# A change to a kernel

A Trainium2 kernel in raw Bass. Each change is traced through the code before it is run; then its result is given, and at the end why.

## The inputs

From the reference program:

~~~python
D_MODEL = 1024
BATCH = 1
SEQ = 1024
DEPTH = 1
PLE_DIM = 256
EPS = 1e-6
GLA_HEADS = 4
GLA_DK = 64
GLA_DV = 128
GLA_RANK = 16
GLA_TAU = 16.0
GLA_CHUNK = 64
GLA_WIDTH = GLA_HEADS * GLA_DV
NSA_HEADS = 8
NSA_KV_HEADS = 2
NSA_GROUP = NSA_HEADS // NSA_KV_HEADS
NSA_DH = 64
NSA_WIDTH = NSA_HEADS * NSA_DH
NSA_KVW = NSA_KV_HEADS * NSA_DH
CMP_LEN = 32
CMP_STRIDE = 16
CMP_HIDDEN = 2 * NSA_DH
SLC_BLOCK = 64
SLC_TOPN = 16
WINDOW = 512
Q_BLOCK = 128
N_BRANCH = 3
ROPE_THETA = 500000.0
ROPE_DIM = NSA_DH // 4
MIX_WIDTH = GLA_WIDTH + NSA_WIDTH
SPLIT_SIZES = [
    GLA_HEADS * GLA_DK,
    GLA_HEADS * GLA_DK,
    GLA_WIDTH,
    GLA_RANK,
    GLA_WIDTH,
    NSA_WIDTH,
    NSA_KVW, NSA_KVW,
    NSA_KVW, NSA_KVW,
    NSA_KVW, NSA_KVW,
    NSA_HEADS * N_BRANCH,
    NSA_WIDTH,
]
IN_WIDTH = int(sum(SPLIT_SIZES))
SPLIT_POINTS = [int(v) for v in np.cumsum(SPLIT_SIZES)[:-1]]
kernel_name = "hymba_gla_nsa_sandwich_ple"
_drawn_inputs = setup_inputs
def setup_inputs(seed: int = 0) -> dict:
    key = jax.random.key(seed)
    ks = jax.random.split(key, 24)
    f32 = jnp.float32
    def nrm(k, shape, scale):
        return jax.random.normal(k, shape, f32) * scale
    def gain(k, shape):
        return 1.0 + 0.01 * jax.random.normal(k, shape, f32)
    L = DEPTH
    return {
        "x": nrm(ks[0], (BATCH, SEQ, D_MODEL), 1.0),
        "p": nrm(ks[1], (DEPTH, BATCH, SEQ, PLE_DIM), 1.0),
        "pre_norm": gain(ks[2], (L, D_MODEL)),
        "w_in": nrm(ks[3], (L, D_MODEL, IN_WIDTH), D_MODEL ** -0.5),
        "gla_a_up": nrm(ks[4], (L, GLA_RANK, GLA_HEADS * GLA_DK), GLA_RANK ** -0.5),
        "gla_a_bias": nrm(ks[5], (L, GLA_HEADS * GLA_DK), 0.1),
        "gla_out_norm": gain(ks[6], (L, GLA_DV)),
        "cmp_pos_k": nrm(ks[7], (L, CMP_LEN, NSA_DH), 0.02),
        "cmp_w1_k": nrm(ks[8], (L, CMP_LEN * NSA_DH, CMP_HIDDEN), (CMP_LEN * NSA_DH) ** -0.5),
        "cmp_w2_k": nrm(ks[9], (L, CMP_HIDDEN, NSA_DH), CMP_HIDDEN ** -0.5),
        "cmp_pos_v": nrm(ks[10], (L, CMP_LEN, NSA_DH), 0.02),
        "cmp_w1_v": nrm(ks[11], (L, CMP_LEN * NSA_DH, CMP_HIDDEN), (CMP_LEN * NSA_DH) ** -0.5),
        "cmp_w2_v": nrm(ks[12], (L, CMP_HIDDEN, NSA_DH), CMP_HIDDEN ** -0.5),
        "w_out": nrm(ks[13], (L, MIX_WIDTH, D_MODEL), MIX_WIDTH ** -0.5),
        "post_norm": gain(ks[14], (L, D_MODEL)),
        "ple_proj": nrm(ks[15], (L, PLE_DIM, D_MODEL), PLE_DIM ** -0.5),
        "ple_gate": nrm(ks[16], (L, D_MODEL, D_MODEL), D_MODEL ** -0.5),
        "ple_norm": gain(ks[17], (L, D_MODEL)),
    }
def setup_inputs(seed=0):
    import zlib
    import numpy as np
    out = dict(_drawn_inputs(seed))
    spreads = {}
    factors = {'pre_norm': 4.432,
     'gla_out_norm': 46.924,
     'cmp_pos_k': 90.107,
     'cmp_pos_v': 157.159,
     'post_norm': 124.55,
     'ple_norm': 200.0,
     'gla_a_bias': 2.776}
    for name, (base, spread) in spreads.items():
        noise = np.random.default_rng([zlib.crc32(name.encode()), seed]).standard_normal(out[name].shape)
        drawn = base * np.exp(spread * noise) if base else spread * noise
        out[name] = __import__('jax').numpy.asarray(drawn.astype(out[name].dtype))
    for name, factor in factors.items():
        out[name] = (out[name] * factor).astype(out[name].dtype)
    return out
~~~

## The kernel

This version passes the check below. Parts that the changes do not touch are left out, as marked.

~~~python
from contextlib import ExitStack
import numpy as np
import concourse.bass as bass
from concourse import mybir
F32 = mybir.dt.float32
F32R = mybir.dt.float32r
BF16 = mybir.dt.bfloat16
U16 = mybir.dt.uint16
U32 = mybir.dt.uint32
ALU = mybir.AluOpType
ACT = mybir.ActivationFunctionType
FREE = mybir.AxisListType.X
P = 128
SEQ, DM = 1024, 1024
NT = SEQ // P
KD = DM // P
EPS = 1e-6
GH, GDK, GDV, RANK = 4, 64, 128, 16
# ... lines 19 to 32 left out
RROWS = 112
# ... lines 34 to 41 left out
def shape_constants():
# ... lines 43 to 69 left out
    for n, z in enumerate(LEVELS):
        g[:, n] = (j // z == t // z) & (j % z < z // 2) & (t % z >= z // 2)
    return c, m, g.reshape(P, -1)
def chunk_plan():
    return [("ag", True, KD, 6, 304), ("gqk", True, KD, 8, 512), ("gv", False, KD, 8, 512),
            ("kv3", False, KD, 8, 512), ("nq", False, KD, 8, 512), ("gz", False, KD, 8, 512),
            ("nzA", True, KD, 4, 512), ("nzB", True, KD, 4, 512),
            ("woA", False, 2 * KD, 8, 512), ("woB", False, 2 * KD, 8, 512),
            ("pgA", False, 2 * KD, 8, 512), ("ppA", False, 2 * (PLE // P), 8, 512),
            ("pgB", False, 2 * KD, 8, 512), ("ppB", False, 2 * (PLE // P), 8, 512)]
def build_program(nc, a):
    chunks = chunk_plan()
    cidx = {c[0]: i for i, c in enumerate(chunks)}
    piece0 = [sum(c[2] for c in chunks[:i]) for i in range(len(chunks) + 1)]
    bank0 = [sum(c[3] for c in chunks[:i]) for i in range(len(chunks) + 1)]
    RAW, SPLIT = 3, 3
# ... lines 86 to 88 left out
    def region(kb):
        at = used[0]
        used[0] += int(kb * 1024)
        return at
    def sb(name, shape, dt, at):
        return nc.alloc_sbuf_tensor_at(name, shape, dt, offset=at)
# ... lines 95 to 97 left out
    R4 = region(22)
# ... lines 99 to 105 left out
    Wh = sb("w_hi", [P, SPLIT, 512], F32R, R2 + 6144)
    Wl = sb("w_lo", [P, SPLIT, 512], F32R, R2 + 12288)
    GQK = sb("gla_qkT", [P, 4, SEQ], F32, R3)
    GV = sb("gla_v", [P, NT, 512], F32, R3 + 16384)
    KSW = sb("rot_keys", [P, NT, 4, DH], F32, R4)
    AG = sb("gate_rank_T", [P, SEQ], F32, R4 + 8192)
    RT = sb("inv_rms_rows", [P, SEQ], F32, R4 + 4096)
    RTZ = sb("inv_rms_rows_again", [P, SEQ], F32, R4 + 16384)
# ... lines 114 to 116 left out
    AGW = sb("rank_w_lo48_hi", [P, KD, RROWS + 256], F32R, R3)
    AGL = sb("rank_w_lo256", [P, KD, 256], F32R, R3 + 11776)
    PW = sb("pos_products", [P, 16, P], F32, R3 + 20480)
    PS_ = sb("pos_sums", [P, 2, P], F32, R3 + 28672)
    SG = sb("sigmoid_tmp", [P, 4, 512], F32, R4 + 8192)
# ... lines 122 to 132 left out
    def sm(name, shape, dt=F32, size=4):
# ... lines 134 to 136 left out
        at = small[0]
        small[0] += (n + 31) // 32 * 32
        assert small[0] <= R8 + int(7.9 * 1024)
        return sb(name, shape, dt, at)
# ... lines 141 to 143 left out
    st2 = sm("stats_gated", [P, 3, 8])
# ... lines 145 to 152 left out
    SU = sm("exp_sum", [P, 4 * 48])
# ... lines 154 to 160 left out
    HCT = sb("cmp_hT", [P, 2, 128], F32, R4)
    SC = sb("cmp_sig", [P, 2, P], F32, R4 + 1024)
    rrow = nc.dram_tensor("inv_rms_row", [1, SEQ], F32, kind="Internal").ap()
    GAU = sb("gla_a_up", [P, 256], F32, R4 + 20480)
    GGN = sb("gla_gain", [P, GDV], F32, R4 + 21504)
    GBI = sb("gla_bias", [P, 2], F32, R4 + 22016)
# ... lines 167 to 169 left out
    GB = sb("gla_b", [P, 2, SEQ], F32, R4 + 12288)
    XB = [sb(f"gla_x{i}", [P, 2, SEQ], F32, at) for i, at in enumerate((R7, R7 + 8192, R6))]
    ATT = sb("gla_att", [P, NT, GH, P], F32, R6 + 16384)
    GM = sb("gla_masks", [P, len(LEVELS), P], F32, R4 + 8192)
    DG = sb("gla_diag", [P, NT, GH], F32, R4 + 20480)
    GBL = sb("gla_decay_last", [P, 2, NT], F32, R4 + 22432)
    KTN = sb("gla_k_dec_tok", [P, NT, 256], F32, R7 + 8192)
    GS = sb("gla_state", [P, NT - 1, 2, P], F32, R4 + 12288)
# ... lines 178 to 183 left out
    PWN = sb("p_win", [P, 2, GRP, WT * P], F32, R4)
    PCM = sb("p_cmp", [P, 2, GRP, 64], F32, R4 + 20480)
# ... lines 186 to 200 left out
    MIX = sb("mixed", [P, NT, DM], F32, R3)
    GPO = sb("post_gain", [P, DM], F32, R4)
    GPL = sb("ple_gain", [P, DM], F32, R4 + 4096)
    TMP = sb("out_tmp", [P, 3, DM], F32, R4 + 8192)
    HTh = sb("hT_hi", [P, KD, SEQ], F32R, R1)
    HTl = sb("hT_lo", [P, KD, SEQ], F32R, R6)
    GATE = sb("ple_gate_e", [P, NT, DM], F32, R3)
# ... lines 208 to 213 stand in the diff
    PSUM = ctx.enter_context(nc.psum_tensor("psum", [P, 8, 512], F32))
    def bank(i):
        return PSUM[:, i, :]
    def sem(name):
        return ctx.enter_context(nc.semaphore(name))
    s_const = sem("const_in")
    s_small = sem("small_in")
# ... lines 221 to 239 left out
    s_xhi = sem("xT_hi_made")
    s_xlo = sem("xT_lo_made")
    s_raw = [sem(f"w_raw_in{i}") for i in range(RAW)]
    s_whi = sem("w_hi_made")
    s_wlo = sem("w_lo_made")
# ... lines 245 to 324 left out
    s_nlo = sem("nsaT_lo")
    s_hss = sem("mix_sumsq")
    s_hr = sem("mix_rms")
    s_hh = sem("h_made")
    s_htr = sem("h_turned")
    s_hhi = sem("hT_hi_made")
    s_hlo = sem("hT_lo_made")
    s_ptr = sem("p_turned")
# ... lines 333 to 338 stand in the diff
    s_tss = sem("last_sumsq")
    s_tr = sem("last_rms")
    s_to = sem("last_normed")
    s_ty = sem("last_gained")
    s_tf = sem("last_tile_made")
    s_oh = sem("h_stored")
    s_acc = sem("out_added")
    s_out = sem("out_stored")
    plain = {"gv", "nq", "woA", "woB"}
    wide = {"woA", "woB", "pgA", "pgB", "ppA", "ppB"}
    def reader(c, b):
        name = chunks[c][0]
        if name in plain:
            return "A" if b % 2 == 0 else "D"
        return "A" if name in ("pgA", "pgB") else "D"
    order = [(c, b) for c in range(len(chunks)) for b in range(chunks[c][3])]
# ... lines 355 to 362 left out
    def wait_chunk_read(eng, c):
        last = {reader(c, b): b for b in range(chunks[c][3])}
        for b in last.values():
            wait_read(eng, c, b)
    piece = [(c, k) for c in range(len(chunks)) for k in range(chunks[c][2])]
    def final_piece(c):
        return chunks[c][2] - (2 if chunks[c][0] in wide else 1)
    def place(c, b):
        col, t = divmod(b, 4)
        return t + 4 * (chunks[c][0][2] == "B"), slice(512 * col, 512 * col + 512)
    used_count = []
    for c, k in piece:
        used_count.append((used_count[-1] if used_count else 0) + (c > 0 and k < final_piece(c)))
    def wait_used(eng, i):
        c, k = piece[i]
        if k < final_piece(c):
            eng.wait_ge(s_wused, used_count[i])
        elif k == chunks[c][2] - 1:
            eng.wait_ge(s_bank, bank0[c + 1])
        else:
            eng.wait_ge(s_bank, bank0[c] + 4)
    def normed(t):
        return TMP[:, t]
    def w_hi(i):
        if i < KD:
# ... lines 388 to 400 stand in the diff
        return AGR[:, i] if i < KD else raw[:, i % RAW]
    def wait_loaded(eng, i):
        if i < KD:
            eng.wait_ge(s_ag[[lo <= i < hi for lo, hi in LOADS].index(True)], 48)
        else:
            eng.wait_ge(s_raw[i % RAW], 16 * ((i - KD) // RAW + 1))
    def turned_parts(u):
        lo, hi = GROUPS[min(u // 4, 2)]
        ks = [2 * (u % 4), 2 * (u % 4) + 1] if u < KD else [u - KD]
        return [(k, lo, hi, bank(3 + u % 5)[:, n * 256:n * 256 + (hi - lo) * P]) for n, k in enumerate(ks)]
# ... lines 411 to 413 left out
    def gla_out(t, h):
        at = t % 2 * 256 + h // 2 * P
        return bank(t // 2 * 2 + h % 2)[:, at:at + P]
# ... lines 417 to 426 left out
    EARLY = 4
# ... lines 428 to 438 left out
    for s, (kv, qt, br) in enumerate(steps):
# ... lines 440 to 443 left out
    for s_, (kv_, qt_, br_) in enumerate(steps):
# ... lines 445 to 473 left out
    def buffer_free(s):
        if s < 6:
            return 0
        late = EARLY <= s // 3 < EARLY + 2 and s % 3 == 1
        return first_unit[s - 5 + late]
# ... lines 479 to 487 left out
    def attention_timeline():
        ops, after = {}, {}
# ... lines 490 to 518 left out
        for u, (kind, _, half) in enumerate(stacks):
            before = [v for v in range(u) if stack_bank[v] == stack_bank[u]]
            late = 16 if u >= soon else 0
            ops["stack_turn", u] = "P", {"q": 600, "k": 600, "c": 450}[kind], late
# ... lines 523 to 527 left out
            ops["stack_hi", u] = "A", {"q": 1200, "k": 600, "c": 280}[kind], late
            after["stack_hi", u] = [("stack_turn", u)]
            ops["stack_lo", u] = "V", {"q": 1390, "k": 690, "c": 290}[kind], late
            after["stack_lo", u] = [("stack_hi", u)]
            if kind == "k":
                pair = stacks[u][1]
                n = 2 * half + pair
                ops["even_keys", n] = "S", 1350, late
                after["even_keys", n] = [("stack_lo", u)]
                ops["even_in", n] = f"even keys {n}", 2700, late
                after["even_in", n] = [("even_keys", n)]
                ops["odd_keys", n] = "S", 650, late
                after["odd_keys", n] = [("even_in", n)]
                ops["odd_in", n] = f"odd keys {n}", 2200, late
                after["odd_in", n] = [("odd_keys", n)]
        for s, step in enumerate(steps):
# ... lines 544 to 570 left out
        for u, (s, i) in enumerate(units):
            j = s // 3
            few = steps[s][2] == 0
            if not few:
                ops["scale", u] = "G", 1038, s
                after["scale", u] = [("gates", s)]
            ops["turn", u] = "P", 380 if few else 600, s
            after["turn", u] = [("cscale", s) if few else ("scale", u), ("low", u - TRING), ("stack_lo", soon - 1)]
# ... lines 579 to 607 left out
        for n in range(2):
            ops["wo_load", n] = "S", 380, 60
            after["wo_load", n] = [("stack_turn", len(stacks) - 1)]
            ops["wo_in", n] = f"first output piece {n}", 2600, 60
# ... lines 612 to 618 left out
        kinds = ["z_turn", "z_hi", "z_lo", "wo_load", "wo_hi", "wo_lo", "wo_mm", "gla_rms", "gla_gate", "values", "half", "output", "gated", "low", "high", "turn", "gate", "gates", "cmax", "cexp", "csub", "cmask", "clow", "cscale", "scale",
# ... lines 620 to 624 left out
        after = {op: [d for d in after[op] if d in ops] for op in ops}
# ... lines 626 to 637 left out
        def lay(backwards, rank, weight):
# ... lines 639 to 644 left out
            while heads:
                best = None
                for kind, op in heads.items():
# ... lines 648 to 650 left out
                    at = max(free.get(eng, 0) - overlap.get(eng, 0), ready[op])
                    key = at + weight * rank[op], at
                    if best is None or key < best[0]:
                        best = key, kind
                (_, at), kind = best
                op = heads.pop(kind)
                eng = ops[op][0]
                free[eng] = end[op] = at + ops[op][1]
# ... lines 659 to 687 left out
    def _(sp):
# ... lines 689 to 693 left out
        def load_rank_pieces(n):
            lo, hi = LOADS[n]
            rows, w = slice(lo * P, hi * P), a["w_in"][0]
            for at, col, size in ((0, NG_, 32), (32, GA, RANK), (48, NKC, 256)):
                sp.dma_start(AGR[:, lo:hi, at:at + size],
                             w[rows, col:col + size].rearrange("(k p) c -> p k c", p=P)).then_inc(s_ag[n], 16)
        def load_piece(i):
            c, k = piece[i]
            name = chunks[c][0]
            if i >= KD + RAW:
                sp.wait_ge(s_wlo, i - RAW + 1)
# ... lines 705 to 709 left out
            if name[:2] in ("wo", "pg", "pp"):
                w = {"wo": a["w_out"], "pg": a["ple_gate"], "pp": a["ple_proj"]}[name[:2]][0]
# ... lines 712 to 739 left out
        sp.wait_ge(s_wlo, KD)
        for n, (w1, w2, pe) in enumerate((("cmp_w1_k", "cmp_w2_k", "cmp_pos_k"),
# ... lines 742 to 748 left out
        for i in range(KD + RAW, piece0[cidx["nzB"]] + RAW):
            load_piece(i)
            if i == piece0[cidx["gqk"]] + 6:
                sp.wait_ge(s_rt, 2)
                sp.dma_start(rrow, RT[0:1, :]).then_inc(s_rst, 16)
            if i == piece0[cidx["nzA"]] + 5:
# ... lines 755 to 757 left out
            if i == piece0[cidx["gv"]] + 4:
# ... lines 759 to 761 left out
        for kind, n in timeline:
            if kind == "load":
                load_piece(piece0[cidx["nzB"]] + n)
            elif kind == "wo_load":
                sp.wait_ge(s_qtr, len(stacks))
                load_piece(piece0[cidx["woA"]] + n)
            elif kind == "masks":
                sp.wait_ge(s_qtr, stacks.index(("q", 3, 0)) + 1)
                sp.dma_start(MK[:], a["masks"]).then_inc(s_mk, 16)
            elif kind == "even_keys":
                even_keys(n % 2, n // 2)
# ... lines 773 to 780 stand in the diff
            elif 0 < n <= NT:
                sp.dma_start(H[:, n - 1], a["x"][0, (n - 1) * P:n * P, :]).then_inc(s_h, 16)
            elif n == NT + 1:
                sp.dma_start(GPO[:], a["post_norm"][0].partition_broadcast(P)).then_inc(s_gn, 16)
                sp.dma_start(GPL[:], a["ple_norm"][0].partition_broadcast(P)).then_inc(s_gn, 16)
        for t in (4, 5):
            sp.wait_ge(s_hh, t + 1)
            sp.dma_start(a["out"][0, t * P:(t + 1) * P, :], H[:, t]).then_inc(s_oh, 16)
# ... lines 789 to 799 left out
    def _(pe):
        pe.wait_ge(s_const, 32)
        def turn_x(u):
            if u >= 5:
                pe.wait_ge(s_xlo, u - 4)
# ... lines 805 to 809 left out
        def project_rank(group, k):
            lo, hi = GROUPS[group]
            pe.wait_ge(s_wlo, k + 1)
            pe.wait_ge(s_xlo, 4 * group + k // 2 + 1 if group < 2 else 2 * KD)
# ... lines 814 to 822 left out
            for m in (1, 2):
                wh = AGW[:, k, RROWS + P * (m - 1):RROWS + P * m]
                wl = AGL[:, k, P * (m - 1):P * m]
                pe.matmul(out(m, P), wh, xh, start=first, stop=False)
                pe.matmul(out(m, P), wh, xl, start=False, stop=False)
                mm = pe.matmul(out(m, P), wl, xh, start=False, stop=last)
# ... lines 829 to 868 left out
        def project(name, tokens, ready=None, begin=0, first_order=None, between={}):
            c = cidx[name]
            _, moving, kt, banks, _ = chunks[c]
            cuts = [(m * P, (m + 1) * P) for m in range(4)]
            for k in range(kt):
                i = piece0[c] + k
                pe.wait_ge(s_wlo, i + 1)
                wh, wl = w_hi(i), w_lo(i)
                kk, col = divmod(k, 2) if name in wide else (k, 0)
                first, final = kk == 0, k >= final_piece(c)
                xh, xl = tokens(kk)
                for b in range(4 * col, 4 * col + 4) if name in wide else range(banks):
# ... lines 881 to 884 left out
                    elif first and c > 0 and b < chunks[c - 1][3]:
                        wait_read(pe, c - 1, b)
                    if moving:
                        lo, hi = cuts[b if name in gate_bank else b // 2]
                        ts = slice(0, 512) if name in gate_bank else slice(b % 2 * 512, b % 2 * 512 + 512)
                        ops = ((wh[:, lo:hi], xh[:, ts]), (wh[:, lo:hi], xl[:, ts]), (wl[:, lo:hi], xh[:, ts]))
                        out = bank(gate_bank[name][b] if name in gate_bank else b)[0:hi - lo, :]
                    else:
                        t = place(c, b)[0] if name in wide else b
                        ts = slice(t * P, t * P + P)
                        ops = ((xh[:, ts], wh), (xh[:, ts], wl), (xl[:, ts], wh))
                        out = bank(b)
                    for n, (lhs, rhs) in enumerate(ops):
# ... lines 898 to 918 left out
        def diagonal(t):
# ... lines 920 to 922 left out
            for ct in range(2):
                at = t * GH + 2 * ct
                mm = pe.matmul(bank(7)[:, at:at + 64], QKP[:, ct, t * P:(t + 1) * P],
# ... lines 926 to 977 left out
        def decay_level(lev, chunk):
# ... lines 979 to 981 left out
            for half in range(2):
# ... lines 983 to 987 left out
                for i in range(4):
                    t = 4 * half + i
                    for ct in range(2):
                        for par in range(2):
                            r, at = slice(64 * par, 64 * par + 64), (2 * i + ct) * 64
# ... lines 993 to 995 left out
                            mm = pe.matmul(bank(level_bank(lev, half, par))[0:m, at:at + 64], own[:, 0:m], later,
# ... lines 997 to 1051 left out
        def gate_piece(k):
            c = cidx["nzB"]
            i = piece0[c] + k
            pe.wait_ge(s_wlo, i + 1)
            wh, wl = Wh[:, i % SPLIT], Wl[:, i % SPLIT]
            for b in range(4):
                at = gate_bank["nzB"][b]
                if k == 0 and at in gate_bank["nzA"]:
                    wait_read(pe, cidx["nzA"], gate_bank["nzA"].index(at))
                elif k == 0:
                    pe.wait_ge(s_oge, gla_out_read(at))
                out, cols = bank(at), slice(b * P, (b + 1) * P)
                pe.matmul(out, wh[:, cols], XTh[:, k, 512:1024], start=(k == 0), stop=False)
                pe.matmul(out, wh[:, cols], XTl[:, k, 512:1024], start=False, stop=False)
                mm = pe.matmul(out, wl[:, cols], XTh[:, k, 512:1024], start=False, stop=False)
            mm.then_inc(s_wused, 1)
        def gate_end(b):
            c = cidx["nzB"]
            out, cols = bank(gate_bank["nzB"][b]), slice(b * P, (b + 1) * P)
            for k in range(WHOLE, KD):
                i = piece0[c] + k
                if b == 0:
                    pe.wait_ge(s_wlo, i + 1)
                wh, wl = Wh[:, i % SPLIT], Wl[:, i % SPLIT]
                pe.matmul(out, wh[:, cols], XTh[:, k, 512:1024], start=False, stop=False)
                pe.matmul(out, wh[:, cols], XTl[:, k, 512:1024], start=False, stop=False)
                mm = pe.matmul(out, wl[:, cols], XTh[:, k, 512:1024], start=False, stop=(k == KD - 1))
# ... lines 1079 to 1142 left out
        def turn(u):
# ... lines 1144 to 1155 left out
            else:
                for g in range(GRP):
                    at = head_column(g)
                    mm = pe.transpose(out[:, at:at + P], probs(s)[:, g, i * P:i * P + P], ident)
# ... lines 1160 to 1222 left out
        project("woA", mixed(0), output_bank)
        pe.wait_ge(s_pin, 16)
        for u in range(4):
            wait_read(pe, cidx["woA"], 4 + u)
# ... lines 1227 to 1230 left out
        project("woB", mixed(1), lambda b: pe.wait_ge(s_pplo, b - 3) if b >= 4 else wait_read(pe, cidx["woA"], b))
        def turn_h(group):
            pe.wait_ge(s_hh, 4 * group + 4)
# ... lines 1234 to 1244 left out
        def turned_p(k):
            return pTh[:, k], pTl[:, k]
        turn_h(0)
        project("pgA", turned_h(0), lambda b: pe.wait_ge(s_hlo, b + 1))
        turn_h(1)
        project("ppA", turned_p, lambda b: pe.wait_ge(s_hlo, KD + b + 1))
        project("pgB", turned_h(1))
        c = cidx["ppB"]
        for t in range(4):
            for half, kk in ((0, 0), (0, 1), (1, 0), (1, 1)):
# ... lines 1255 to 1265 stand in the diff
    def _(act):
        chain = [0]
        def link(ins):
            chain[0] += 1
            ins.then_inc(s_a, 1)
            act.wait_ge(s_a, chain[0])
        act.wait_ge(s_const, 32)
        act.activation(first_table[:], CT[:, C_ONE:C_ONE + 2], ACT.Copy)
        def split_hi(i):
# ... lines 1275 to 1281 stand in the diff
        def take_hi(u):
            act.wait_ge(s_xtr, u + 1)
            for k, lo, hi, ps in turned_parts(u):
                ins = act.activation(XTh[:, k, lo * P:hi * P], ps, ACT.Copy, scale=gpre[:, k:k + 1])
            ins.then_inc(s_xhi, 1)
        def sum_squares(t):
            act.wait_ge(s_x[t], 16)
            link(act.activation(DUMP[:, 0], XN[:, t], ACT.Square, accum_out=st[:, 0, t:t + 1]))
# ... lines 1290 to 1302 left out
        for k in range(SPLIT):
            split_hi(KD + k)
        for half in range(2):
            act.wait_ge(s_rrow, half + 1)
            act.activation(RT[:, half * 512:half * 512 + 512], bank(6 + half), ACT.Copy).then_inc(s_rt, 1)
        def read_out(c, banks=None):
            name = chunks[c][0]
            for b in banks or range(chunks[c][3]):
                ps, done = bank(b), bank0[c] + b + 1
                mine = reader(c, b) == "A"
                out = None
                if name in plain and mine:
                    act.wait_ge(s_bank, done)
                    scale = st[:, 2, b:b + 1] if name in ("gv", "nq") else 1.0
                    if name == "gv":
                        out = GV[:, b]
                    elif name == "nq":
                        act.wait_ge(s_kdec, 1)
                        out = NQ[:, b].rearrange("p h d -> p (h d)")
                    else:
                        t, cols = place(c, b)
                        out = MIX[:, t, cols]
                    act.activation(out, ps, ACT.Copy, scale=scale).then_inc(s_eva, 1)
                elif name == "kv3":
                    act.wait_ge(s_bank, done)
                    v = ps.rearrange("p (r w c) -> p r w c", r=2, w=2)
                    act.activation(KSW[:, b].rearrange("p (r c) d -> p r (c d)", r=2), v[:, :, 0], ACT.Copy,
                                   scale=st[:, 2, b:b + 1])
                    act.activation(VS[:, b, :, :, 0:DH], v[:, :, 1].rearrange("p r (c d) -> p r c d", c=2),
                                   ACT.Copy, scale=st[:, 2, b:b + 1]).then_inc(s_vhi, 1)
                elif name == "gz":
                    act.wait_ge(s_bank, done)
                    if b >= 2:
                        wait_read(act, c, b - 2)
                    else:
                        act.wait_ge(s_cp, 2 * len(LEVELS))
                    act.activation(SG[:, b % 2], ps, ACT.Sigmoid, scale=st[:, 2, b:b + 1]).then_inc(s_sig, 1)
                elif name == "nzA":
                    gate_sigmoid(0, b)
                elif name in ("pgA", "pgB"):
                    act.wait_ge(s_bank, done)
                    t, cols = place(c, b)
                    act.activation(GATE[:, t, cols], ps, ACT.Sigmoid).then_inc(s_eva, 1)
# ... lines 1346 to 1353 left out
        def softplus(n):
# ... lines 1355 to 1359 left out
            if n == 1:
                act.activation(GLS[:], GLS[:], ACT.Exp, scale=-1.0).then_inc(s_soft, 1)
            else:
                act.activation(GLS[:], GLS[:], ACT.Ln, bias=1.0).then_inc(s_sp, 1)
        def decay_exponents(lev):
            z, x = LEVELS[lev], XB[lev % 3]
            act.wait_ge(s_dec_d, lev + 1)
            act.activation(halves(x, z, True), halves(x, z, True), ACT.Exp, scale=-1.0 / 16)
            act.activation(halves(x, z, False), halves(x, z, False), ACT.Exp, scale=1.0 / 16).then_inc(s_dec_e, 1)
        def decays_from_start():
            act.wait_ge(s_lv, 10)
            act.activation(XB[1][:], GB[:], ACT.Exp, scale=1.0 / 16).then_inc(s_dec_t, 1)
            act.activation(GBL[:], GB[:].rearrange("p c (t j) -> p c t j", j=P)[:, :, :, P - 1], ACT.Exp,
                           scale=1.0 / 16)
        def decays_to_end():
            act.wait_ge(s_ddk, 1)
            act.activation(XB[2][:], XB[2][:], ACT.Exp, scale=1.0 / 16).then_inc(s_dec_t, 1)
        def keys_to_tokens():
            act.wait_ge(s_qdec, 1)
            for w in range(4):
                act.wait_ge(s_kt, w + 1)
                act.activation(KTN[:, 2 * w:2 * w + 2].rearrange("p t c -> p (t c)"), bank(w),
                               ACT.Copy).then_inc(s_ktn, 1)
        def gla_outputs():
            for t in range(NT):
                act.wait_ge(s_o, t // 2 * 2 + 2)
                act.activation(GV[:, t].rearrange("p (c r v) -> p c r v", c=2, r=2), gla_out_tile(t),
                               ACT.Copy).then_inc(s_oge, 1)
# ... lines 1388 to 1395 left out
        def split_chunk(name, between, start=0):
            c = cidx[name]
            for k in range(start, chunks[c][2]):
                split_hi(piece0[c] + k)
                for job in between.get(k, ()):
                    job()
        split_chunk("gqk", {}, start=SPLIT)
        split_hi(piece0[cidx["gv"]])
        split_hi(piece0[cidx["gv"]] + 1)
        softplus(0)
        act.wait_ge(s_cb, 1)
        act.activation(CB[:], bank(7)[:, 0:2], ACT.Copy).then_inc(s_cbr, 1)
# ... lines 1408 to 1418 left out
        for par in range(2):
            r = slice(64 * par, 64 * par + NCMP)
            ins = act.activation(VC[r, :, par, 0:DH], bank(5)[r, 0:P].rearrange("p (c d) -> p c d", c=2), ACT.Copy)
# ... lines 1422 to 1425 left out
        split_chunk("kv3", {1: [lambda: read_out(cidx["gv"])], 4: [lambda: decay_exponents(3)],
                            5: [lambda: decay_exponents(4)], 6: [lambda: decay_exponents(5)]})
        split_chunk("nq", {1: [lambda: read_out(cidx["kv3"])], 3: [lambda: decay_exponents(6)],
                           4: [decays_from_start], 5: [decays_to_end]})
        split_chunk("gz", {1: [lambda: read_out(cidx["nq"]), keys_to_tokens]})
        split_chunk("nzA", {1: [lambda: read_out(cidx["gz"]), gla_outputs],
# ... lines 1432 to 1435 left out
        split_hi(piece0[cidx["nzB"]])
        split_hi(piece0[cidx["nzB"]] + 1)
        read_out(cidx["nzA"])
        def stack_hi(u):
# ... lines 1440 to 1442 left out
            if kind == "q":
                for par in range(2):
                    ins = act.activation(QS[0:64, 2 * h + par, cols], ps[64 * par:64 * par + 64], ACT.Copy)
            elif kind == "k":
                ins = act.activation(k_hi(2 * h + 1)[:, cols], ps, ACT.Copy)
            else:
                ins = act.activation(KC1[:, :, 0:NCMP], ps[:, 0:P].rearrange("p (c j) -> p c j", c=2)[:, :, 0:NCMP],
                                     ACT.Copy)
            ins.then_inc(s_qhi, 1)
        def exponent(n):
# ... lines 1453 to 1456 left out
            act.activation(probs(s)[:, g, 0:nk], probs(s)[:, g, 0:nk], ACT.Exp, bias=NM[:, n:n + 1],
                           scale=-1.0, accum_out=SU[:, n:n + 1]).then_inc(s_exp, 1)
        def compressed_low(s):
# ... lines 1460 to 1466 left out
            act.activation(probs(s)[:, :, 0:NCMP], low, ACT.Copy).then_inc(s_clow, 1)
        def compressed_exponent(s):
            act.wait_ge(s_csub, compressed_count(s))
            x = probs(s)[:, :, 0:NCMP]
            act.activation(x, x, ACT.Exp, scale=-1.0).then_inc(s_cexp, 1)
        def tile_hi(u):
# ... lines 1473 to 1477 left out
            elif u < 3:
                act.wait_ge(s_wlo, piece0[cidx["nzB"] + 1])
            else:
                act.wait_ge(s_bank, bank0[cidx["nzB"] + 1])
            act.activation(PTh[:, u % 4, 0:w], bank(4 + u % TRING)[:, 0:w], ACT.Copy).then_inc(s_phi, 1)
        def output_half(j):
# ... lines 1484 to 1486 left out
            act.activation(OB[:], bank(6 + j % ORING)[64:128], ACT.Copy).then_inc(s_ob, 1)
        def z_hi(u):
            act.wait_ge(s_mtr, u + 1)
            act.activation(MGh[:, u % 4, u // 4 * 512:u // 4 * 512 + 512], bank(u % 4), ACT.Copy).then_inc(s_mhi, 1)
        for kind, n in timeline:
            if kind == "z_hi":
                z_hi(n)
            elif kind == "wo_hi":
                split_hi(piece0[cidx["woA"]] + n)
# ... lines 1496 to 1505 left out
            elif kind == "gate_hi":
                split_hi(piece0[cidx["nzB"]] + n)
            elif kind == "gate_sig":
                for b in range(4):
                    gate_sigmoid(1, b)
            elif kind == "stack_hi":
                stack_hi(n)
        def squares(x, t, total, done):
            act.activation(SQ[:, t % 2], x[:, t], ACT.Square, accum_out=total[:, 0, t:t + 1]).then_inc(done, 1)
# ... lines 1515 to 1521 stand in the diff
        def turn_p():
            for u in range(4):
                act.wait_ge(s_ptr, u + 1)
                act.activation(pTh[:, u // 2, u % 2 * 512:u % 2 * 512 + 512], bank(4 + u),
                               ACT.Copy).then_inc(s_pphi, 1)
        def mix_squares(group):
            wait_chunk_read(act, cidx["wo" + "AB"[group]])
            for t in range(4 * group, 4 * group + 4):
                squares(MIX, t, st, s_hss)
        def turn_h(group):
            for k in range(KD):
                act.wait_ge(s_htr, KD * group + k + 1)
                act.activation(HTh[:, k, 512 * group:512 * group + 512], bank(k), ACT.Copy).then_inc(s_hhi, 1)
        def gate_squares():
            for t in range(4):
                wait_read(act, cidx["ppA"], 4 + t)
                squares(GATE, t, st2, s_ess)
        def split_nsa():
            act.wait_ge(s_nend, 2 * NT)
            for m in range(4):
                if m == 2:
                    wait_used(act, piece0[cidx["woA"]] + 1)
                act.activation(MNh[:, m], NZ[:, m], ACT.Copy).then_inc(s_nhi, 1)
        output_work("woA", {3: [split_nsa]}, start=2)
# ... lines 1546 to 1555 stand in the diff
                if t >= 2:
# ... lines 1557 to 1562 stand in the diff
            pool.tensor_scalar(mean_eps, total, 1.0 / n, EPS, ALU.mult, ALU.add).then_inc(s_mean, 1)
            mean_count[0] += 1
            pool.wait_ge(s_mean, mean_count[0])
            pool.tensor_tensor(out, mean_eps, CT[:, C_HALF:C_HALF + 1].to_broadcast([P, width]),
                               ALU.pow).then_inc(done, 1)
        mean_count = [0]
        pool.wait_ge(s_const, 32)
        def x_rms(group):
            ts = slice(4 * group, 4 * group + 4)
            pool.wait_ge(s_a, sum(t < ts.stop for t in SUM_ACT))
            pool.wait_ge(s_ssq_d, sum(t < ts.stop for t in SUM_DVE))
            inverse_rms(st[:, 1, ts], st[:, 2, ts], st[:, 0, ts], DM, 4, s_rms)
        def split_lo(i):
            c, k = piece[i]
            w = chunks[c][4]
            pool.wait_ge(s_whi, i + 1)
            if i < KD:
                pool.tensor_tensor(AGW[:, i, 0:48], AGR[:, i, 0:48], AGW[:, i, RHI:RROWS].bitcast(F32), ALU.subtract)
                pool.tensor_tensor(AGL[:, i], AGR[:, i, 48:304], AGW[:, i, RROWS:].bitcast(F32),
                                   ALU.subtract).then_inc(s_wlo, 1)
                return
            pool.tensor_tensor(w_lo(i)[:, 0:w], w_in(i)[:, 0:w],
                               w_hi(i)[:, 0:w].bitcast(F32), ALU.subtract).then_inc(s_wlo, 1)
# ... lines 1586 to 1590 left out
        def gla_rms(half):
            ts = slice(4 * GH * half, 4 * GH * half + 4 * GH)
            pool.wait_ge(s_og, 4 * half + 4)
            inverse_rms(GSS[:, 1, ts], GSS[:, 2, ts], GSS[:, 0, ts], GDV, 4 * GH, s_orms)
# ... lines 1595 to 1602 left out
        for i in range(piece0[cidx["nzB"]] + 2):
# ... lines 1604 to 1607 left out
            c, k = piece[i]
            if (chunks[c][0], k) in decayed:
                decay_keys(decayed[chunks[c][0], k])
            if chunks[c][0] == "nzA" and k == 3:
# ... lines 1612 to 1623 left out
        def compressed_less_max(s):
            x = probs(s)[:, :, 0:NCMP]
            pool.wait_ge(s_csum, compressed_count(s))
            pool.tensor_tensor(x, x, NM[:, GRP * s:GRP * s + GRP].unsqueeze(2).to_broadcast([P, GRP, NCMP]),
                               ALU.subtract).then_inc(s_csub, 1)
# ... lines 1629 to 1651 left out
        for kind, n in timeline:
            if kind == "gate_lo":
                split_lo(piece0[cidx["nzB"]] + n)
            elif kind == "wo_lo":
                split_lo(piece0[cidx["woA"]] + n)
# ... lines 1657 to 1666 left out
            elif kind == "csub":
                compressed_less_max(n)
            elif kind == "gated":
                gated_output(n)
            elif kind == "gates":
                gates(n)
            elif kind == "cscale":
# ... lines 1674 to 1681 stand in the diff
                    pool.wait_ge(total, n)
                    ts = slice(n - 4, n)
                    inverse_rms(stats[:, 1, ts], stats[:, 2, ts], stats[:, 0, ts], DM, 4, done)
        def last_rms(t):
            ts = slice(4 + t, 5 + t)
            pool.wait_ge(s_tss, 2 * t + 2)
            pool.tensor_scalar(st2[:, 1, ts], st2[:, 0, ts], st2[:, 1, ts], EPS, ALU.add, ALU.add).then_inc(s_mean, 1)
            mean_count[0] += 1
            pool.wait_ge(s_mean, mean_count[0])
            pool.tensor_tensor(st2[:, 2, ts], st2[:, 1, ts], CT[:, C_HALF:C_HALF + 1], ALU.pow).then_inc(s_tr, 1)
        def add_last(t):
# ... lines 1693 to 1699 stand in the diff
        add_last(1)
        last_rms(3)
    @block.vector
    def _(dve):
        chain = [0]
        def link(ins):
            chain[0] += 1
# ... lines 1707 to 1716 left out
        def take_lo(u):
            dve.wait_ge(s_xhi, u + 1)
            for k, lo, hi, ps in turned_parts(u):
                cols = slice(lo * P, hi * P)
                ins = dve.scalar_tensor_tensor(XTl[:, k, cols], ps, gpre[:, k:k + 1], XTh[:, k, cols].bitcast(F32),
                                               ALU.mult, ALU.subtract)
            ins.then_inc(s_xlo, 1)
# ... lines 1724 to 1741 left out
        def read_out(c, banks=None):
            name = chunks[c][0]
            for b in banks or range(chunks[c][3]):
# ... lines 1745 to 1761 left out
                elif name == "kv3":
                    dve.wait_ge(s_vhi, b + 1)
                    v = ps.rearrange("p (r w c) -> p r w c", r=2, w=2)[:, :, 1]
                    for r in range(2):
                        ins = dve.scalar_tensor_tensor(VS[:, b, r, :, DH:P], v[:, r].rearrange("p (c d) -> p c d", c=2),
                                                       st[:, 2, b:b + 1], VS[:, b, r, :, 0:DH].bitcast(F32),
                                                       ALU.mult, ALU.subtract)
# ... lines 1769 to 1789 left out
                elif name in ("ppA", "ppB"):
                    dve.wait_ge(s_bank, done)
                    t, cols = place(c, b)
                    g = GATE[:, t, cols]
                    dve.tensor_tensor(g, ps, g, ALU.mult).then_inc(s_evd, 1)
        def rotate(x, cos, sin, n, tmp):
# ... lines 1796 to 1810 left out
            dve.tensor_tensor(x1, x1, t2, ALU.subtract)
# ... lines 1812 to 1822 left out
        def level_diff(lev):
# ... lines 1824 to 1827 left out
            dve.tensor_tensor(x[:].rearrange("p c (n z) -> p (c n) z", z=z), b2,
                              b2[:, :, z // 2 - 1:z // 2].to_broadcast([P, 2 * SEQ // z, z]),
                              ALU.subtract).then_inc(s_dec_d, 1)
# ... lines 1831 to 1850 left out
        read_out(cidx["ag"], range(3))
        raise_rank(0)
        read_out(cidx["ag"], range(3, 6))
# ... lines 1854 to 1861 left out
        read_out(cidx["gqk"])
# ... lines 1863 to 1877 left out
        for par in range(2):
            r = slice(64 * par, 64 * par + NCMP)
            ins = dve.tensor_tensor(VC[r, :, par, DH:P], bank(5)[r, 0:P].rearrange("p (c d) -> p c d", c=2),
                                    VC[r, :, par, 0:DH].bitcast(F32), ALU.subtract)
# ... lines 1882 to 1885 left out
        link(dve.scalar_tensor_tensor(GLZ[:], GLZ[:], 0.0, GLS[:], ALU.min, ALU.subtract))
        one = CT[:, C_ONE:C_ONE + 1].to_broadcast([P, P])
        for ct in range(2):
            for t in range(NT):
                ts = slice(t * P, (t + 1) * P)
                ins = dve.tensor_tensor_scan(GB[:, ct, ts], one, GLZ[:, ct, ts], 0.0, ALU.mult, ALU.add)
# ... lines 1892 to 1904 left out
        read_out(cidx["gv"])
# ... lines 1906 to 1912 left out
        read_out(cidx["kv3"])
# ... lines 1914 to 1918 left out
        dve.tensor_tensor(XB[2][:].rearrange("p c (t j) -> p (c t) j", j=P),
                          b3[:, :, P - 1:P].to_broadcast([P, 2 * NT, P]), b3, ALU.subtract).then_inc(s_ddk, 1)
# ... lines 1921 to 1929 left out
        read_out(cidx["nq"])
# ... lines 1931 to 1944 left out
        read_out(cidx["gz"])
# ... lines 1946 to 1968 left out
        def stack_lo(u):
# ... lines 1970 to 1972 left out
            if kind == "q":
                for par in range(2):
                    ins = dve.tensor_tensor(QS[64:128, 2 * h + par, cols], ps[64 * par:64 * par + 64],
                                            QS[0:64, 2 * h + par, cols].bitcast(F32), ALU.subtract)
            elif kind == "k":
                ins = dve.tensor_tensor(k_lo(2 * h + 1)[:, cols], ps, k_hi(2 * h + 1)[:, cols].bitcast(F32), ALU.subtract)
            else:
                for kc in (KC1, KC2):
                    dve.memset(kc[:, :, NCMP:NCMP + 1].bitcast(F32), 0.0)
                ins = dve.tensor_tensor(KC2[:, :, 0:NCMP],
                                        ps[:, 0:P].rearrange("p (c j) -> p c j", c=2)[:, :, 0:NCMP],
                                        KC1[:, :, 0:NCMP].bitcast(F32), ALU.subtract)
# ... lines 1985 to 2027 left out
        def tile_lo(u):
# ... lines 2029 to 2033 left out
            dve.tensor_tensor(PTl[:, u % 4, 0:w], bank(4 + u % TRING)[:, 0:w], PTh[:, u % 4, 0:w].bitcast(F32),
                              ALU.subtract).then_inc(s_plo, 1)
# ... lines 2036 to 2049 left out
        def z_lo(u):
            cols = slice(u // 4 * 512, u // 4 * 512 + 512)
            dve.wait_ge(s_mhi, u + 1)
            dve.tensor_tensor(MGl[:, u % 4, cols], bank(u % 4), MGh[:, u % 4, cols].bitcast(F32),
                              ALU.subtract).then_inc(s_mlo, 1)
# ... lines 2055 to 2071 left out
        for m in range(4):
            dve.wait_ge(s_nhi, m + 1)
            dve.tensor_tensor(MNl[:, m], NZ[:, m], MNh[:, m].bitcast(F32), ALU.subtract).then_inc(s_nlo, 1)
        def add_normed(x, t, stats, gain, done):
            link(dve.scalar_tensor_tensor(TMP[:, t % 3], x[:, t], stats[:, 2, t:t + 1], gain[:],
                                          ALU.mult, ALU.mult))
            dve.tensor_tensor(H[:, t], H[:, t], TMP[:, t % 3], ALU.add).then_inc(done, 1)
        def make_h(group):
            dve.wait_ge(s_hr, group + 1)
            for t in range(4 * group, 4 * group + 4):
                add_normed(MIX, t, st, GPO, s_hh)
        def turn_h(group):
            for k in range(KD):
                cols = slice(group * 512, group * 512 + 512)
                dve.wait_ge(s_hhi, KD * group + k + 1)
                dve.tensor_tensor(HTl[:, k, cols], bank(k), HTh[:, k, cols].bitcast(F32),
                                  ALU.subtract).then_inc(s_hlo, 1)
        read_out(cidx["woA"])
        for u in range(4):
            cols = slice(u % 2 * 512, u % 2 * 512 + 512)
            dve.wait_ge(s_pphi, u + 1)
            dve.tensor_tensor(pTl[:, u // 2, cols], bank(4 + u), pTh[:, u // 2, cols].bitcast(F32),
                              ALU.subtract).then_inc(s_pplo, 1)
# ... lines 2095 to 2097 left out
        read_out(cidx["woB"])
        turn_h(0)
        make_h(1)
        turn_h(1)
        read_out(cidx["ppA"])
        dve.wait_ge(s_er, 1)
        for t in range(4):
            add_normed(GATE, t, st2, GPL, s_eo)
        def last_e(t, half):
            cols = slice(512 * half, 512 * half + 512)
# ... lines 2108 to 2121 stand in the diff
                cols = slice(512 * half, 512 * half + 512)
                dve.scalar_tensor_tensor(H[:, 4 + t, cols], y[:, cols], st2[:, 2, 4 + t:5 + t], H[:, 4 + t, cols],
                                         ALU.mult, ALU.add).then_inc(s_tf, 1)
        dve.wait_ge(s_eo, 4)
# ... lines 2126 to 2133 stand in the diff
_INS = ["x", "p", "pre_norm", "w_in", "gla_a_up", "gla_a_bias", "gla_out_norm", "cmp_pos_k", "cmp_w1_k",
        "cmp_w2_k", "cmp_pos_v", "cmp_w1_v", "cmp_w2_v", "w_out", "post_norm", "ple_proj", "ple_gate",
        "ple_norm"]
def kernel(**inputs):
    import numpy as _np
    import concourse.bacc as _bacc
    from concourse import mybir as _mybir
    from concourse.bass_utils import run_bass_kernel_spmd as _run
# ... lines 2142 to 2152 left out
~~~

## The check

Each version is built for the chip and then run in the instruction-level simulator with its race detector on. The run must end, and the outputs must be finite and agree with the reference within bounds. A version can fail by a data race, a semaphore race, a deadlock, NaN or inf, wrong values, a read of memory that it has not written, or a refusal by the build. The simulator fills memory that was never written with NaN and refuses most reads of bytes that still belong to an earlier tile.

## Change 1, to the kernel above

~~~diff
--- before.py
+++ after.py
@@ -208,6 +208,7 @@
     SQ = sb("squares", [P, 2, DM], F32, R5 + 8192)
     PR = sb("p_tok", [P, NT, PLE], F32, R5)
     WX = sb("w_last", [P, 2, 2, 512], F32R, R5)
+    WXR = [sb(f"w_last_raw{j}", [P, 512], F32, at) for j, at in enumerate((R4 + 20480, R4))]
     YL = sb("gained_last", [P, DM], F32, R4)
     pTh = sb("pT_ple_hi", [P, 2, SEQ], F32R, R7)
     pTl = sb("pT_ple_lo", [P, 2, SEQ], F32R, R7 + 8192)
@@ -333,6 +334,10 @@
     s_pphi = sem("p_hi_made")
     s_pplo = sem("p_lo_made")
     s_ess = sem("e_sumsq")
+    s_xraw = sem("w_last_raw_in")
+    s_xhi = sem("w_last_hi_made")
+    s_xlo = sem("w_last_lo_made")
+    s_yg = sem("last_e_gained")
     s_er = sem("e_rms")
     s_eo = sem("out_made")
     s_te = sem("last_e_made")
@@ -388,13 +393,11 @@
             return AGW[:, i, RHI:]
         if 0 <= i - piece0[cidx["woA"]] < 2:
             return WEh[i - piece0[cidx["woA"]]][:]
-        late = i - (len(piece) - 2)
-        return Wh[:, i % SPLIT] if late < 0 else WX[:, late, 0]
+        return Wh[:, i % SPLIT]
     def w_lo(i):
         if 0 <= i - piece0[cidx["woA"]] < 2:
             return WEl[i - piece0[cidx["woA"]]][:]
-        late = i - (len(piece) - 2)
-        return Wl[:, i % SPLIT] if late < 0 else WX[:, late, 1]
+        return Wl[:, i % SPLIT]
     def w_in(i):
         if 0 <= i - piece0[cidx["woA"]] < 2:
             return WE[i - piece0[cidx["woA"]]][:]
@@ -773,8 +776,12 @@
             elif kind == "odd_keys":
                 odd_keys(n % 2, n // 2)
         sp.wait_ge(s_pv, len(units))
-        for i in range(piece0[cidx["woA"]] + 2, len(piece)):
+        for i in range(piece0[cidx["woA"]] + 2, len(piece) - 2):
             load_piece(i)
+            if i == piece0[cidx["pgB"]] + 4:
+                sp.wait_ge(s_hh, NT)
+                for j in range(2):
+                    sp.dma_start(WXR[j][:], a["ple_proj"][0, P:2 * P, 512 * j:512 * j + 512]).then_inc(s_xraw, 16)
             n = i - piece0[cidx["woA"]] - RAW
             if n == 0:
                 sp.dma_start(PR[:], a["p"][0, 0].rearrange("(t p) d -> p t d", p=P)).then_inc(s_pin, 16)
@@ -1255,11 +1262,16 @@
                 i, b = piece0[c] + 2 * kk + half, 4 * half + t
                 if kk == 0:
                     wait_read(pe, cidx["pgB"], b)
-                pe.wait_ge(s_wlo, i + 1)
+                if kk:
+                    pe.wait_ge(s_xlo, 2)
+                    wh, wl = WX[:, half, 0], WX[:, half, 1]
+                else:
+                    pe.wait_ge(s_wlo, i + 1)
+                    wh, wl = w_hi(i), w_lo(i)
                 ts = slice((4 + t) * P, (5 + t) * P)
-                pe.matmul(bank(b), pTh[:, kk, ts], w_hi(i), start=(kk == 0), stop=False)
-                pe.matmul(bank(b), pTh[:, kk, ts], w_lo(i), start=False, stop=False)
-                mm = pe.matmul(bank(b), pTl[:, kk, ts], w_hi(i), start=False, stop=(kk == 1))
+                pe.matmul(bank(b), pTh[:, kk, ts], wh, start=(kk == 0), stop=False)
+                pe.matmul(bank(b), pTh[:, kk, ts], wl, start=False, stop=False)
+                mm = pe.matmul(bank(b), pTl[:, kk, ts], wh, start=False, stop=(kk == 1))
                 if kk == 1:
                     mm.then_inc(s_bank, 1)
     @block.scalar
@@ -1275,7 +1287,7 @@
             c, k = piece[i]
             w = chunks[c][4]
             wait_loaded(act, i)
-            if i >= KD + SPLIT and i < len(piece) - 2 and not 0 <= i - piece0[cidx["woA"]] < 2:
+            if i >= KD + SPLIT and not 0 <= i - piece0[cidx["woA"]] < 2:
                 own = 0 <= i - SPLIT - piece0[cidx["woA"]] < 2
                 wait_used(act, i - SPLIT - 2 * own)
             act.activation(w_hi(i)[:, 0:w], w_in(i)[:, 0:w], ACT.Copy).then_inc(s_whi, 1)
@@ -1515,7 +1527,7 @@
             act.wait_ge(done, t + 1)
         def output_work(name, between, start=0):
             c = cidx[name]
-            for k in range(start, chunks[c][2]):
+            for k in range(start, chunks[c][2] - 2 * (name == "ppB")):
                 split_hi(piece0[c] + k)
                 for job in between.get(k, ()):
                     job()
@@ -1546,10 +1558,14 @@
         output_work("woB", {1: [lambda: read_out(cidx["woA"]), turn_p], 3: [lambda: mix_squares(0)]})
         output_work("pgA", {1: [lambda: read_out(cidx["woB"]), lambda: turn_h(0)], 3: [lambda: mix_squares(1)]})
         output_work("ppA", {1: [lambda: read_out(cidx["pgA"]), lambda: turn_h(1)]})
-        output_work("pgB", {3: [gate_squares]})
-        output_work("ppB", {2: [lambda: read_out(cidx["pgB"], range(4))]})
-        read_out(cidx["pgB"], range(4, 8))
-        for t in range(4):
+        def split_last():
+            act.wait_ge(s_xraw, 32)
+            for j in range(2):
+                act.activation(WX[:, j, 0], WXR[j][:], ACT.Copy).then_inc(s_xhi, 1)
+        output_work("pgB", {3: [gate_squares], 8: [split_last]})
+        output_work("ppB", {})
+        read_out(cidx["pgB"])
+        def last_squares(t):
             for half in range(2):
                 cols = slice(512 * half, 512 * half + 512)
                 act.wait_ge(s_te, 2 * t + half + 1)
@@ -1557,6 +1573,16 @@
                     act.wait_ge(s_tss, 2 * t + half - 3)
                 act.activation(SQ[:, t % 2, cols], GATE[:, 4 + t, cols], ACT.Square, scale=DM ** -0.5,
                                accum_out=st2[:, half, 4 + t:5 + t]).then_inc(s_tss, 1)
+        def scale_last(t):
+            act.wait_ge(s_tr, t + 1)
+            act.wait_ge(s_yg, 2 * t + 2)
+            act.activation(normed(t)[:], normed(t)[:], ACT.Copy, scale=st2[:, 2, 4 + t:5 + t]).then_inc(s_to, 1)
+        last_squares(0)
+        last_squares(1)
+        scale_last(0)
+        last_squares(2)
+        scale_last(1)
+        last_squares(3)
     @block.gpsimd
     def _(pool):
         def inverse_rms(mean_eps, out, total, n, width, done):
@@ -1674,8 +1700,13 @@
                 compressed_scale(n)
             elif kind == "scale":
                 scale_pool(n)
-        for i in range(piece0[cidx["woA"]] + 2, len(piece)):
+        for i in range(piece0[cidx["woA"]] + 2, len(piece) - 2):
             split_lo(i)
+            if i == piece0[cidx["pgB"]] + 8:
+                for j in range(2):
+                    pool.wait_ge(s_xhi, j + 1)
+                    pool.tensor_tensor(WX[:, j, 1], WXR[j][:], WX[:, j, 0].bitcast(F32),
+                                       ALU.subtract).then_inc(s_xlo, 1)
             for name, stats, total, n, done in (("woB", st, s_hss, 4, s_hr), ("pgA", st, s_hss, 8, s_hr),
                                                 ("pgB", st2, s_ess, 4, s_er)):
                 if i == piece0[cidx[name]] + 5:
@@ -1693,7 +1724,15 @@
             pool.wait_ge(s_to, t + 1)
             pool.wait_ge(s_oh, 16 * 2)
             pool.dma_start(a["out"][0, (4 + t) * P:(5 + t) * P, :], normed(t)[:], accum_op=ALU.add).then_inc(s_acc, 16)
+        def gain_last(t, half):
+            cols = slice(512 * half, 512 * half + 512)
+            pool.wait_ge(s_te, 2 * t + half + 1)
+            pool.tensor_tensor(normed(t)[:, cols], GATE[:, 4 + t, cols], GPL[:, cols], ALU.mult).then_inc(s_yg, 1)
+        gain_last(0, 0)
+        gain_last(0, 1)
         last_rms(0)
+        gain_last(1, 0)
+        gain_last(1, 1)
         last_rms(1)
         add_last(0)
         last_rms(2)
@@ -2108,14 +2147,12 @@
             dve.wait_ge(s_bank, bank0[cidx["ppB"]] + 2 * t + half + 1)
             g = GATE[:, 4 + t, cols]
             dve.tensor_tensor(g, bank(4 * half + t), g, ALU.mult).then_inc(s_te, 1)
-        def last_out(t):
-            dve.wait_ge(s_tr, t + 1)
-            dve.scalar_tensor_tensor(normed(t)[:], GATE[:, 4 + t], st2[:, 2, 4 + t:5 + t], GPL[:],
-                                     ALU.mult, ALU.mult).then_inc(s_to, 1)
-        def last_tile(t):
+        def last_gained(t):
             y = (TMP[:, 2], YL[:])[t - 2]
             dve.wait_ge(s_te, 2 * t + 2)
             dve.tensor_tensor(y, GATE[:, 4 + t], GPL[:], ALU.mult).then_inc(s_ty, 1)
+        def last_tile(t):
+            y = (TMP[:, 2], YL[:])[t - 2]
             dve.wait_ge(s_ty, t - 1)
             dve.wait_ge(s_tr, t + 1)
             for half in range(2):
@@ -2126,8 +2163,9 @@
         for t in range(4):
             last_e(t, 0)
             last_e(t, 1)
-            if t in (1, 2):
-                last_out(t - 1)
+            if t == 2:
+                last_gained(2)
+        last_gained(3)
         last_tile(2)
         last_tile(3)
     ctx.close()
~~~

### Trace

1. The diff in order.
- `WXR`: two raw [P,512] F32 buffers, at R4+20480 and R4.
- Semaphores: `s_xraw`, `s_xhi`, `s_xlo`, `s_yg`.
- `w_hi`/`w_lo`: the WX case is dropped.
- SP: stops at `len(piece) - 2` and loads WXR after piece pgB+4, behind `s_hh >= NT`.
- PE ppB: kk=1 reads WX behind `s_xlo >= 2`.
- ACT: `split_hi` guard, `output_work` two pieces shorter for ppB, `split_last` in pgB at k=8, full `read_out(pgB)` afterwards, `last_squares` and `scale_last`.
- Pool: loop shortened, WX low halves after pgB+8, `gain_last` filling TMP[0] and TMP[1].
- DVE: `last_out` removed, `last_gained` split from `last_tile`.

2. Space. WXR[0] takes 512*4 = 2048 bytes from R4+20480 to R4+22528, and `region(22)` is 22528 bytes, so it ends exactly at the region's end. TMP covers R4+8192 to R4+20480, so it does not touch WXR[0]. WXR[1] takes R4 to R4+2048, the first half of `GPO` and of `YL`. WX is 2*2*512*4 = 8192 bytes from R5, ending where SQ begins at R5+8192. The layout closes.

3. GPO against WXR[1]. Is GPO still being read when the DMA arrives? Its readers are `make_h(0)` and `make_h(1)`; `add_normed` makes the last increment of `s_hh` after its link has waited for the GPO read. SP waits `s_hh >= 8`, which covers all 8 tiles. Closed.

4. Can that SP wait deadlock? `make_h(1)` needs `s_hr >= 2`, from Pool at pgA+5, which needs ACT's `mix_squares(1)` at pgA k=3. Those pieces are loaded well before pgB+4. DVE reaches `make_h(1)` after `turn_h(0)`, fed by PE and ACT work before pgB. Nothing in that chain needs piece pgB+5. Closed.

5. New semaphores, by Python name. The passing code has `s_xhi = sem("xT_hi_made")` and `s_xlo = sem("xT_lo_made")`. The diff adds `s_xhi = sem("w_last_hi_made")` and `s_xlo = sem("w_last_lo_made")` further down in the same function. The hardware names differ, so two new semaphores exist, but the Python variables now refer only to them. The engine bodies are defined later, so every use takes the later binding. Who increments them then?
- ACT `take_hi`: `ins.then_inc(s_xhi, 1)` per unit.
- DVE `take_lo`: `ins.then_inc(s_xlo, 1)` per unit, after `dve.wait_ge(s_xhi, u + 1)`.
- ACT `split_last`: `s_xhi` +1 twice.
- Pool: `s_xlo` +1 twice.

6. Early phase. `turn_x`, `take_hi`, `take_lo` and `project_rank` all use the replaced pair consistently. `turned_parts` gives two k-tiles per unit for u<8 and one k-tile `u - KD` for u=8..15, so there are 16 units, matching the PE wait `2 * KD` = 16. The x transposition works as before, and the new pair holds 16 and 16 when it is over.

7. Late phase, Pool side. After `split_lo(pgB+8)`, for j=0 it executes `pool.wait_ge(s_xhi, 1)` with the semaphore at 16, and for j=1 `wait_ge(s_xhi, 2)`, also met. The intended values would be 17 and 18. Does something else order Pool after ACT's write of `WX[:, j, 0]`? The last wait before is in `split_lo(pgB+8)`: `s_whi >= i+1`. ACT makes that increment in `split_hi(pgB+8)`, and only then runs job 8, `act.wait_ge(s_xraw, 32)` followed by the two copies. The write is therefore after the increment that Pool saw, with no edge from the write to the read. `act.activation(WX[:, j, 0], WXR[j][:], ACT.Copy)` and Pool's read of `WX[:, j, 0]` are unordered.

8. WXR itself. Pool has no wait on `s_xraw`, and the broken `s_xhi` was its only route to it. Does a later SP piece carry the order? Pool's `s_whi` for pgB+8 depends on `wait_loaded` for pgB+8, whose DMA was issued after the WXR DMAs. The Trainium skill's DMA page states that completion is not FIFO per issuing engine and that a dependent access needs the completion semaphore. But the same page says each engine's increment lands only after every earlier write from that SDMA engine, and all these DMAs are 128-partition copies on SP's queue, so the DMA write of WXR against Pool's read is likely no second unordered pair.

9. PE side. `pe.wait_ge(s_xlo, 2)` is met with 16 in place. PE has waited `s_wlo` for ppB's first pieces, and Pool makes those increments after issuing its WX subtractions on its own queue. Does that close the WX reads? The skill's PSUM page calls GpSimdE a strict FIFO queue, but its GPSIMD page warns that consecutive Pool instructions are not a barrier between cores. Even granting order there, it orders PE after Pool and leaves step 7 open. For ACT's writes, PE's `s_wlo` traces through `s_whi` of ppB pieces, issued by ACT after `split_last`; that does not protect Pool's earlier read.

10. Is this a semaphore race instead? `s_xlo` has two producers, DVE for 1..16 and Pool for 17..18, but Pool's come after all early waits have been passed through the rank projection and the following pieces. `s_xhi` has ACT alone, in order. The waits at 1 and 2 are always met by the same early increments. The waits are stale, not ambiguous, so the failure is in the data they should protect.

11. Remaining places. `gain_last` waits `s_te` at 1..4 for t=0,1 and writes TMP[0] and TMP[1], all after the DVE products on GATE; ACT's `scale_last` waits `s_yg >= 2` and `>= 4`, matching four increments. `last_rms(t)` waits `s_tss >= 2t+2`, with `last_squares(0)`, `(1)` ahead of `scale_last(0)`; no cycle. `last_gained(2)` and `(3)` make `s_ty` 1 and 2, as `t - 1` asks. `read_out(pgB)` moved after ppB's splits needs only pgB's banks; ppB's two k=0 pieces wait `wait_used` on earlier pgB pieces, which PE consumes without ppB. No hang appears.

12. Weighing. The edge from ACT's WX copy to Pool's subtraction is missing on every schedule, and the two overlap closely, since Pool proceeds straight after pgB+8 while ACT does two 512-column copies. Wrong low halves, possibly finite or stale, would be the consequence, but the detector should meet the unordered WX accesses first. The forecast is a data race, caused by the reused names `s_xhi` and `s_xlo`.

Verdict before the run: it fails with a data race (chance of passing: 3 in 100).

### Result

The version failed with a data race.

~~~text
RaceCondition: Single-core race (core 0)
READ(w_last_143) without proper synchronization with prior op WRITE(w_last_143) which is Activation instruction #673, but this READ is only synchronized with Activation instructions through #672.
Prior Instruction I-7525 : ACT Activation wait:S[w_last_raw_in]>=32 out=[dt.float32r@w_last_143_set:[[2048, 128], [1, 512]]] in=[dt.float32@w_last_raw0_144_set:[[512, 128], [1, 512]], 0, 1, 0] func=ActivationFunctionType.Copy  update:S[w_last_hi_made]++1
Current Instruction I-8418 :  PL TensorTensor wait:S[w_last_hi_made]>=1 out=[dt.float32r@w_last_143_set+512:[[2048, 128], [1, 512]]] in=[dt.float32@w_last_raw0_144_set:[[512, 128], [1, 512]], dt.float32@w_last_143_set:[[2048, 128], [1, 512]]] op=AluOpType.subtract  update:S[w_last_lo_made]++1
~~~

## Trying a fix

Steps 5 and 7 found this fault. The race is over `w_last_143`: Activation I-7525 (#673) writes, and Pool I-8418 reads while ordered only through #672. Its `S[w_last_hi_made]>=1` was already met by `take_hi`, which reuses the rebound name. Distinct names for the late pair restore both meanings.

~~~diff
--- before.py
+++ after.py
@@ -336,6 +336,6 @@
     s_ess = sem("e_sumsq")
     s_xraw = sem("w_last_raw_in")
-    s_xhi = sem("w_last_hi_made")
-    s_xlo = sem("w_last_lo_made")
+    s_wlast_hi = sem("w_last_hi_made")
+    s_wlast_lo = sem("w_last_lo_made")
     s_yg = sem("last_e_gained")
     s_er = sem("e_rms")
@@ -1264,5 +1264,5 @@
                     wait_read(pe, cidx["pgB"], b)
                 if kk:
-                    pe.wait_ge(s_xlo, 2)
+                    pe.wait_ge(s_wlast_lo, 2)
                     wh, wl = WX[:, half, 0], WX[:, half, 1]
                 else:
@@ -1562,5 +1562,5 @@
             act.wait_ge(s_xraw, 32)
             for j in range(2):
-                act.activation(WX[:, j, 0], WXR[j][:], ACT.Copy).then_inc(s_xhi, 1)
+                act.activation(WX[:, j, 0], WXR[j][:], ACT.Copy).then_inc(s_wlast_hi, 1)
         output_work("pgB", {3: [gate_squares], 8: [split_last]})
         output_work("ppB", {})
@@ -1705,7 +1705,7 @@
             if i == piece0[cidx["pgB"]] + 8:
                 for j in range(2):
-                    pool.wait_ge(s_xhi, j + 1)
+                    pool.wait_ge(s_wlast_hi, j + 1)
                     pool.tensor_tensor(WX[:, j, 1], WXR[j][:], WX[:, j, 0].bitcast(F32),
-                                       ALU.subtract).then_inc(s_xlo, 1)
+                                       ALU.subtract).then_inc(s_wlast_lo, 1)
             for name, stats, total, n, done in (("woB", st, s_hss, 4, s_hr), ("pgA", st, s_hss, 8, s_hr),
                                                 ("pgB", st2, s_ess, 4, s_er)):
~~~

The late pair now starts at zero, so Pool waits for each copy by ACT, and through it for the 32 of `s_xraw`; PE waits for both subtractions. The early transposition gets its own pair back. No semaphore is added. The waits now really block, but ACT's copies need only pgB+8 and `s_hh`, so no cycle appears. A fault in the reordered tail could still have been hidden; the traced counts there agree. Chance of passing: 88 in 100.

The patched version passed the check.

The pass confirms the cure: the late waits now count only ACT's two copies and Pool's two subtractions, though the patched version was not run on a chip. The whole change stays, with no order beyond what it intended. The forecast's "ACT's copies need only pgB+8 and `s_hh`" is false: `act.wait_ge(s_xraw, 32)` and `gate_squares` at k=3, behind reads of `ppA`, come first too. No other printed place needs mending.

## Why change 1 failed

The rule comes from the code and the message: a wait orders a read only if its value cannot be reached before the producer's increment. Before the change the last two pieces went through `split_hi` and `split_lo`, where `s_whi >= i + 1` counts every piece, so no earlier increment could meet it.

A chip would be exposed too (not run). The Trainium skill's architecture page says engines synchronize only through semaphores, so Pool could subtract bytes that ACT has not written.

The trace in hindsight. Steps 5 and 7 decided the case and hold: the rebinding, and an `s_whi` increment for pgB+8 that precedes the copy. The message settles that pair. Step 8's pair, Pool reading `WXR` after its DMA, is not the reported pair; in the patched version `s_wlast_hi` also follows ACT's `s_xraw >= 32`. Step 9's stale PE wait is gone as well, since `s_wlast_lo` reaches 2 only from Pool's two subtractions. The pass also supports step 11's finding of no hang and its `s_yg`, `s_tss` and `s_ty` counts.

To carry over. When a change adds Python-named semaphores to one long build function, search for earlier bindings of those names, and list every increment that lands on the new object before trusting a small wait value.
